# A change to a kernel

A Trainium2 kernel in Tile for eight cores. Each change is traced through the code before it is run; then its result is given, and at the end why.

## The inputs

From the reference program:

~~~python
D_MODEL = 1024
BATCH = 1
SEQ = 512
DEPTH = 1
N_MEM = 256
D_MIX = D_MODEL
POOL_WIDTH = D_MIX // 2
POOL_WINDOWS = (2, 4, 8, 16)
POOL_GROUPS = len(POOL_WINDOWS)
POOL_GROUP_DIM = POOL_WIDTH // POOL_GROUPS
SGU_WIDTH = D_MIX - POOL_WIDTH
SGU_HEADS = 4
SGU_HEAD_DIM = SGU_WIDTH // SGU_HEADS
CHUNK = 128
D_IN_PROJ = POOL_WIDTH + 2 * SGU_WIDTH
XATTN_HEADS = 4
XATTN_HEAD_DIM = D_MODEL // XATTN_HEADS
D_FF = 2816
CONV_WIDTH = 3
EPS = 1e-6
ATTN_HEADS = 8
HEAD_DIM = 64
ATTN_WIDTH = ATTN_HEADS * HEAD_DIM
CONV_WIDTH_2 = D_MODEL - ATTN_WIDTH
CONV_KERNEL = 31
FFN_KERNEL = 3
BLOCK_Q = 128
IN_WIDTH = 3 * ATTN_WIDTH + 2 * CONV_WIDTH_2
_drawn_inputs = setup_float32
def setup_float32(seed=0):
    out = dict(first_inputs(seed))
    for name, value in second_inputs(seed + 1).items():
        if name != "x":
            out[name + "_2"] = value
    return out
def setup_float32(seed=0):
    import zlib
    import numpy as np
    out = dict(_drawn_inputs(seed))
    spreads = {}
    factors = {'sgu_g': 3.735,
     'sgu_b': 2.856,
     'norm_xattn_g': 8.0,
     'mem_norm_g': 7.955,
     'conv_b': 4.377,
     'norm1_g_2': 5.606,
     'q_norm_g_2': 8.0,
     'k_norm_g_2': 8.0,
     'conv_dw_b_2': 8.0,
     'conv_ln_g_2': 24.484,
     'conv_ln_b_2': 47.431,
     'norm2_g_2': 5.4,
     'ffn_dw_b_2': 31.167,
     'norm_ffn_g': 3.893}
    for name, (base, spread) in spreads.items():
        noise = np.random.default_rng([zlib.crc32(name.encode()), seed]).standard_normal(out[name].shape)
        drawn = base * np.exp(spread * noise) if base else spread * noise
        out[name] = __import__('jax').numpy.asarray(drawn.astype(out[name].dtype))
    for name, factor in factors.items():
        out[name] = (out[name] * factor).astype(out[name].dtype)
    return out
def setup_inputs():
    return {k: jnp.asarray(v).astype(jnp.bfloat16) for k, v in setup_float32(0).items()}
~~~

## The kernel

This version passes the check below. Parts that the changes do not touch are left out, as marked.

~~~python
import numpy as np
import ml_dtypes
import concourse.bass as bass
from concourse import mybir
BF = mybir.dt.bfloat16
F16 = mybir.dt.float16
F32 = mybir.dt.float32
I32 = mybir.dt.int32
A = mybir.ActivationFunctionType
O = mybir.AluOpType
AX = mybir.AxisListType
G = [list(range(8))]
EPS = 1e-6
C8 = ("core_a", "core_b", "hbm")
def input_shard_spec():
    return {
        "wk": (None, None, C8),
        "wv": (None, None, C8),
        "w_down": (None, C8, None),
        "w_down_2": (None, C8, None),
    }
def _tables():
# ... lines 23 to 35 left out
def kernel(tc, ins, outs):
    nc = tc.nc
    out = outs[0]
    PE, V, S, P, Q = nc.tensor, nc.vector, nc.scalar, nc.gpsimd, nc.sync
# ... lines 40 to 47 left out
    ):
        r_kv = sb.tile([128, 8, 768], F16, name="r_kv")
        r_h = [sb.tile([128, 2048], F16, name=f"r_h{i}") for i in range(2)]
        r_rs = sb.tile([128, 8, 64], F32, name="r_rs")
        r_dn = [sb.tile([128, 8, 2, 64], F16, name=f"r_dn{i}") for i in range(4)]
        r_at = sb.tile([64, 8, 64], F16, name="r_at")
        r_cv = sb.tile([128, 8, 64], F16, name="r_cv")
        r_m = sb.tile([128, 8, 8], F32, name="r_m")
# ... lines 56 to 58 left out
            def gather(dst, src, pat=None):
                n = len(src.shape)
                f = " ".join("abcd"[: n - 1])
                pat = pat or f"R p {f} -> S p R {f}"
                sem = sems.pop()
                inc = cc.remote_dma_broadcast_einops(dst, src, remote_sem=sem, repeat=pat)
                cc.wait_inc(sem, inc, acquire=[dst])
            def alltoall(dst, src):
                n = len(src.shape)
                f = " ".join("abcd"[: n - 2])
                sem = sems.pop()
                inc = cc.remote_dma_broadcast_einops(
                    dst, src, remote_sem=sem, rearrange=f"R p S {f} -> S p R {f}")
                cc.wait_inc(sem, inc, acquire=[dst])
            _body(tc, nc, ins, out, sb, wk, pp, gather, alltoall, d_core, d_mask, d_sq,
                  r_kv, r_h, r_rs, r_dn, r_at, r_cv, r_m)
def _body(tc, nc, ins, out, sb, wk, pp, gather, alltoall, d_core, d_mask, d_sq,
# ... lines 76 to 80 left out
    PE, V, S, P, Q = nc.tensor, nc.vector, nc.scalar, nc.gpsimd, nc.sync
    def psum(shape, dt=F32):
        return pp.tile(shape, dt, name="bank", tag="bank")
    def mm(o, l, r, s, e, pin=False, **k):
        i = PE.matmul(o, lhsT=l, rhs=r, start=s, stop=e, **k)
        if pin:
            tc.keep_in_program_order(i)
    def pin(i):
        return tc.keep_in_program_order(i)
# ... lines 90 to 95 left out
    w_in = [sb.tile([128, 8, 512], BF, name=f"w_in{i}") for i in range(3)]
    w_v, w_p, w_u = w_in
    def load_in(eng, i):
        c = (1024, 0, 512)[i]
        for h in range(2):
            eng.dma_start(out=w_in[i][:, 4 * h:4 * h + 4, :],
                          in_=ins["w_in"][0, 512 * h:512 * h + 512, c:c + 512].rearrange("(k p) f -> p k f", p=128))
    va = sb.tile([32, 128], BF, name="va")
    sqt = sb.tile([128, 256], BF, name="sqt")
    S.dma_start(out=sqt[:], in_=d_sq[:, :])
    for i, n in enumerate(["norm_mix_g", "mem_norm_g", "norm_xattn_g"]):
        S.dma_start(out=va[8 * i:8 * i + 8, :], in_=rows(ins[n][0]))
    S.dma_start(out=va[24:28, :], in_=rows(ins["sgu_g"][0]))
    S.dma_start(out=va[28:32, :], in_=rows(ins["pool_scale"][0]))
    load_in(S, 0)
    xa = p1.tile([128, 1024], BF, name="xa")
    xh = p1.tile([16, 1024], BF, name="xh")
# ... lines 113 to 120 left out
    core = p1.tile([128, 257], F32, name="core")
    P.dma_start(out=core[:], in_=d_core[bass.ds(ppid, 1), :].broadcast_to([128, 257]))
    swt = p1.tile([64, 4, 128], BF, name="swt")
    sw = ins["sgu_w"][0]
    P.dma_start(out=swt[:, :, 0:64], in_=sw[:, bass.ds(ppar * 64, 64), bass.ds(ppar * 64, 64)].rearrange("h t s -> t h s"))
    P.dma_start(out=swt[:, :, 64:128], in_=sw[:, bass.ds(ppar * 64, 64), bass.ds((1 - ppar) * 64, 64)].rearrange("h t s -> t h s"))
    mskt = p1.tile([64, 128], BF, name="mskt")
    P.dma_start(out=mskt[:], in_=d_mask[bass.ds(ppar, 1), :, :].rearrange("o t s -> (o t) s"))
    sgb = p1.tile([128, 4, 64], BF, name="sgb")
    P.dma_start(out=sgb[:], in_=ins["sgu_b"][0:1, :, bass.ds(ppar * 64, 64)].broadcast_to([128, 4, 64]))
    pw = p1.tile([128, 4, 128], BF, name="pw")
    P.dma_start(out=pw[:], in_=ins["pool_w"][0].rearrange("g c d -> c g d"))
    va1 = sb.tile([34, 128], BF, name="va1")
    V.memset(va1[:], 0.0)
    vb = sb.tile([33, 128], BF, name="vb")
    V.memset(vb[:], 0.0)
    cv = p1.tile([4, 3, 384], BF, name="cv")
# ... lines 138 to 155 left out
    def some(n):
        for _ in range(n):
            o, i = small.pop(0)
            Q.dma_start(out=o, in_=i)
    memt = p1.tile([128, 2, 1024], BF, name="memt")
    Q.dma_start(out=memt[:], in_=ins["mem"][0].rearrange("(b p) f -> p b f", p=128))
    w_k = p1.tile([128, 8, 128], BF, name="w_k")
    Q.dma_start(out=w_k[:], in_=ins["wk"][0].rearrange("(k p) f -> p k f", p=128))
    w_v2 = p1.tile([128, 8, 128], BF, name="w_v2")
    Q.dma_start(out=w_v2[:], in_=ins["wv"][0].rearrange("(k p) f -> p k f", p=128))
    some(2)
    def big(n, tag=None):
        w = sb.tile([128, 8, 1024], BF, name=n, tag=tag or n)
        for i in range(2):
            Q.dma_start(out=w[:, 4 * i:4 * i + 4, :],
                        in_=ins[n][0, 512 * i:512 * i + 512, :].rearrange("(k p) f -> p k f", p=128))
            some(3)
        return w
# ... lines 174 to 177 left out
    for i in range(2):
        w = sb.tile([128, 4, 1024], BF, name=f"wo{i}", tag=f"w_in{i}")
        Q.dma_start(out=w[:], in_=ins["wo"][0, 512 * i:512 * i + 512, :].rearrange("(k p) f -> p k f", p=128))
        w_o.append(w)
    def load_up(up, i):
        if i == 0:
            wt_ = sb.tile([128, 2, 8, 352], BF, name="wu0", tag="w_out")
            wu = [wt_[:, g] for g in range(2)]
        else:
            wu = [sb.tile([128, 8, 352], BF, name=f"wu{i}{g}", tag=f"w_in{g}") for g in range(2)]
            for t in wu:
                after_ag(t[0:1, 0, 0:1])
            wu = [t[:] for t in wu]
        for g in range(2):
            Q.dma_start(out=wu[g], in_=ins[up][0, :, bass.ds(pid * 352 + g * 2816, 352)].rearrange("(k p) f -> p k f", p=128))
        return wu
    def load_dn(dn, i):
        wd = sb.tile([128, 3, 1024], BF, name=f"wd{i}", tag=["w_in2", "wd1"][i])
        after_ag(wd[0:1, 0, 0:1])
        Q.dma_start(out=wd[:, 0:2, :], in_=ins[dn][0, 0:256, :].rearrange("(k p) f -> p k f", p=128))
        Q.dma_start(out=wd[0:96, 2, :], in_=ins[dn][0, 256:352, :])
        return wd
    def after_ag(ap):
        V.tensor_copy(ap, r_rs[0:1, 0, 0:1])
    wu1 = load_up("w_up", 0)
    identh = sb.tile([128, 128], F16, name="identh")
    identf = sb.tile([128, 128], F32, name="identf")
    V.tensor_copy(identh[:], identb)
    V.tensor_copy(identf[:], identb)
    ntri = sb.tile([128, 128], F16, name="ntri")
    nones = sb.tile([128, 128], F16, name="nones")
    V.tensor_copy(ntri[:], sqt[:, 128:256])
    V.memset(nones[:], -1.0)
    nident = sb.tile([128, 128], F16, name="nident")
    V.tensor_scalar(out=nident[:], in0=identb, scalar1=-1.0, scalar2=None, op0=O.mult)
    onesf = sb.tile([128, 128], F32, name="onesf")
    V.memset(onesf[:], 1.0)
    onesb = sb.tile([128, 128], BF, name="onesb")
    V.memset(onesb[:], 1.0)
    onesh = sb.tile([128, 128], F16, name="onesh")
    V.memset(onesh[:], 1.0)
    def mm_(o, l, r, s, e):
        return PE.matmul(o, lhsT=l, rhs=r, start=s, stop=e)
    def warm(n):
        t = psum([128, 512])
        for i in range(n):
            tc.keep_in_program_order(mm_(t[:], onesb[:], wz[:], True, True))
    wz = sb.tile([128, 512], BF, name="wz")
# ... lines 226 to 229 left out
    ga = sb.tile([128, 32], F32, name="ga")
# ... lines 231 to 233 left out
    def rsqrt(dst, src, shape, scale, eps=EPS, rows=slice(0, 128)):
        m, y, a = (wk.tile(shape, F32, name=f"rs_{c}")[rows] for c in "mya")
        ii = wk.tile(shape, I32, name="rs_i")[rows]
        V.tensor_scalar(out=m, in0=src, scalar1=scale, scalar2=eps, op0=O.mult, op1=O.add)
        V.tensor_scalar(out=ii, in0=m.bitcast(I32), scalar1=1, scalar2=None, op0=O.arith_shift_right)
        V.tensor_scalar(out=y.bitcast(I32), in0=ii, scalar1=-1.0, scalar2=float(0x5f3759df), op0=O.mult, op1=O.add)
        for it in range(2):
            V.tensor_tensor(a, y, y, op=O.mult)
            V.scalar_tensor_tensor(out=a, in0=a, scalar=-0.5, in1=m, op0=O.mult, op1=O.mult)
            V.scalar_tensor_tensor(out=(dst if it == 1 else y), in0=a, scalar=1.5, in1=y, op0=O.add, op1=O.mult)
    def bc(ap, n):
        return ap.unsqueeze(2).broadcast_to([ap.shape[0], ap.shape[1], n])
    def bcm(ap, k):
        return ap.unsqueeze(1).broadcast_to([ap.shape[0], k, ap.shape[1]])
    def pair(pool, name, n=64, dt=F32, tag=None):
        return [pool.tile([128, 4, n], dt, name=f"{name}{i}", tag=f"{tag or name}{i}") for i in range(2)]
    def table(func, after):
        t = wk.tile([128, 1], F32, name="tbl")
        S.activation(t[0:after.shape[0]], after[:, 0:1], func, scale=0.0)
    def hsl(i):
        return slice(4 * i, 4 * i + 4)
    table(A.Gelu, onesf)
    junk = p1.tile([128, 1024], BF, name="junk")
    ssa = sb.tile([128, 2], F32, name="ssa")
# ... lines 258 to 260 left out
    rsa = sb.tile([128, 2], F32, name="rsa")
# ... lines 262 to 277 left out
    V.tensor_scalar(out=rsa[0:16, 1:2], in0=rsa[0:16, 1:2], scalar1=core[0:16, 0:1], scalar2=None, op0=O.mult)
# ... lines 279 to 281 left out
    XA = [(xgh[0], k) for k in range(4)] + [(xgl[0], k) for k in range(4)] + \
# ... lines 283 to 286 left out
    vg = p1.tile([128, 512], F32, name="vg")
    S.activation(vg[:], pv[:], A.Gelu, scale=rsa[:, 0:1])
    st = sb.tile([128, 6], F32, name="st")
    V.bn_stats(st[:], vg[:])
    mv = sb.tile([128, 2], F32, name="mv")
    V.bn_aggr(mv[:], st[:])
    rv = sb.tile([128, 1], F32, name="rv")
    rsqrt(rv[:], mv[:, 1:2], [128, 1], 1.0)
    nmv = sb.tile([128, 1], F32, name="nmv")
    V.scalar_tensor_tensor(out=nmv[:], in0=mv[:, 0:1], scalar=-1.0, in1=rv[:], op0=O.mult, op1=O.mult)
    vh = p1.tile([128, 512], F16, name="vh")
    vl = p1.tile([128, 512], F16, name="vl")
    S.activation(vh[:], vg[:], A.Identity, scale=rv[:, 0:1], bias=nmv[:, 0:1])
    V.tensor_scalar(out=vg[:], in0=vg[:], scalar1=rv[:, 0:1], scalar2=nmv[:, 0:1], op0=O.mult, op1=O.add)
    V.tensor_tensor(vl[:], vg[:], vh[:], op=O.subtract)
    dg = p1.tile([128, 80], F32, name="dg")
    V.tensor_scalar(out=dg[0:64, 16:80], in0=identf[0:64, 0:64], scalar1=rsa[0:64, 0:1], scalar2=None, op0=O.mult)
    V.tensor_scalar(out=dg[0:16, 0:16], in0=identf[0:16, 0:16], scalar1=rsa[0:16, 1:2], scalar2=None, op0=O.mult)
# ... lines 305 to 307 left out
    rb = p1.tile([128, 80], F32, name="rb")
# ... lines 309 to 313 left out
    swT = p1.tile([128, 4, 64], BF, name="swT")
# ... lines 315 to 323 left out
    wk32 = p1.tile([128, 8, 128], F32, name="wk32")
    wkh = p1.tile([128, 8, 128], F16, name="wkh")
    wkl = p1.tile([128, 8, 128], F16, name="wkl")
    wvg = p1.tile([128, 8, 128], F16, name="wvg")
# ... lines 328 to 331 left out
    ssm = sb.tile([128, 2], F32, name="ssm")
    for b in range(2):
        tc.keep_in_program_order(S.activation(junk[:], memt[:, b, :], A.Square, accum_out=ssm[:, b:b + 1]))
    rsm = sb.tile([128, 2], F32, name="rsm")
# ... lines 336 to 342 left out
    p32 = p1.tile([128, 4, 80], F32, name="p32")
    V.tensor_tensor(p32[:], ppp[:], bcm(rb[:], 4), op=O.mult)
    s2 = p1.tile([128, 4, 80], F32, name="s2")
    s4 = p1.tile([128, 4, 80], F32, name="s4")
    s8 = p1.tile([128, 4, 80], F32, name="s8")
# ... lines 348 to 350 left out
    d32 = p1.tile([128, 4, 64], F32, name="d32")
# ... lines 352 to 358 left out
    dh = p1.tile([128, 4, 64], F16, name="dh")
    dl = p1.tile([128, 4, 64], F16, name="dl")
    S.copy(dh[:], d32[:])
    V.tensor_tensor(dl[:], d32[:], dh[:], op=O.subtract)
    u32 = p1.tile([128, 4, 64], F32, name="u32")
# ... lines 364 to 367 left out
    dgm = p1.tile([128, 2, 128], F32, name="dgm")
    prm = psum([128, 2, 128])
    for b in range(2):
        V.tensor_scalar(out=dgm[:, b], in0=identf[:], scalar1=rsm[:, b:b + 1], scalar2=None, op0=O.mult)
        mm(prm[:, b], onesf[:], dgm[:, b], True, True)
    rmb = p1.tile([128, 256], F32, name="rmb")
    V.tensor_copy(rmb[:], prm[:].rearrange("p b t -> p (b t)"))
    s_kv = p1.tile([128, 768], F16, name="s_kv")
# ... lines 376 to 391 left out
    z32 = p1.tile([128, 4, 64], F32, name="z32")
# ... lines 393 to 396 left out
    yl = pair(p1, "yl", 64, F16)
    def split(hi, lo, src):
        S.copy(hi[:], src[:])
        V.tensor_tensor(lo[:], src[:], hi[:], op=O.subtract)
# ... lines 401 to 404 left out
    def wsel(w, k):
        return w[k // 4][:, k % 4, :] if isinstance(w, list) else w[:, k, :]
    def proj(w, *acts):
        ps = [psum([128, 4, 64]) for _ in range(2)]
        for kh in range(2):
            for m in range(8):
                for ai, act in enumerate(acts):
                    for k in range(4):
                        mm(ps[m // 4][:, m % 4, :], wsel(w, 4 * kh + k)[:, 128 * m:128 * m + 128], act[kh][:, k, :],
                           kh == 0 and m % 4 == 0 and ai == 0 and k == 0, kh == 1 and ai == len(acts) - 1 and k == 3,
                           skip_group_check=True)
        return ps
    def sumsq(h32, pool_, name):
        q = pair(wk, "sq", 64, BF)
        ps = psum([128, 64])
        for i in range(2):
            S.activation(q[i][:], h32[i][:], A.Square)
            for k in range(4):
                mm(ps[:], onesb[:], q[i][:, k, :], i == 0 and k == 0, i == 1 and k == 3)
        return ps
    k32 = p1.tile([128, 256], F32, name="k32")
# ... lines 426 to 440 left out
    ga1 = sb.tile([128, 34], F32, name="ga1")
    V.tensor_copy(ga1[:], pva1[:])
    g_ffn, g_fin, g_n1, g_n2 = (ga1[:, 8 * i:8 * i + 8] for i in range(4))
    gqk = sb.tile([64, 1], F32, name="gqk")
    V.tensor_tensor(gqk[:], ga1[0:64, 32:33], ga1[0:64, 33:34], op=O.mult)
    gqk = gqk[:, 0:1]
    pvb = psum([128, 34], BF)
    PE.transpose(pvb[:, 0:33], vb[:], identb[0:33, 0:33])
    gb = sb.tile([128, 33], F32, name="gb")
    V.tensor_copy(gb[:], pvb[:, 0:33])
    lnh = sb.tile([128, 16], F16, name="lnh")
    V.tensor_scalar(out=lnh[:], in0=gb[:, 17:33], scalar1=0.5, scalar2=None, op0=O.mult)
    W = (128, 128, 96)
    pcv = psum([128, 9, 4], BF)
# ... lines 455 to 457 left out
    gc = sb.tile([128, 9, 4], F32, name="gc")
    V.tensor_copy(gc[:], pcv[:])
    pss = sumsq(h1, p1, "h1")
    pq = proj(w_q, ah, al)
    rq = p1.tile([128, 64], F32, name="rq")
# ... lines 463 to 467 left out
        V.scalar_tensor_tensor(out=q32[i][:], in0=pq[i][:], scalar=1.0 / 16, in1=bcm(rq[:], 4), op0=O.mult, op1=O.mult)
        split(qh[i], ql[i], q32[i])
    nmx = sb.tile([128, 2], F32, name="nmx")
    sme = sb.tile([128, 2], F32, name="sme")
    rse = sb.tile([128, 2], F32, name="rse")
    e16 = [p1.tile([128, 256], F16, name=f"e16{i}") for i in range(2)]
    prT = [p1.tile([128, 2, 128], F16, name=f"prT{i}") for i in range(2)]
# ... lines 475 to 493 left out
        V.tensor_scalar(out=e16[hp][:], in0=e16[hp][:], scalar1=rse[:, c], scalar2=None, op0=O.mult)
# ... lines 495 to 513 left out
    p2cm = tc.sbuf_pool(name="p2", bufs=1, reuse_waits="tile")
    p2 = p2cm.__enter__()
    def send_h(i, h32, g):
        for hf in range(2):
            s = p2.tile([128, 4, 64], F16, name=f"s_h{i}{hf}")
            V.tensor_tensor(s[:], h32[hf][:], bc(g[:, hsl(hf)], 64), op=O.mult)
            gather(rh2[hf], s[:], "R p k t -> S p k R t")
        ps = sumsq(h32, p2, f"x{i}")
        s_rs = p2.tile([128, 64], F32, name=f"s_rs{i}")
        rsqrt(s_rs[:], ps[:], [128, 64], 1.0 / 1024)
        gather(r_rs[:], s_rs[:])
    hs = [p2.tile([128, 514], F16, name=f"hs{i}") for i in range(4)]
    for t in hs:
        P.memset(t[:, 0:2], 0.0)
    def ffn(i, wu, wd, first, done):
        rr = r_rs
        rbc = rr[:].rearrange("p r t -> p (r t)")
        def conv(eng, h_, t, w, j, g):
            c = gc[0:w, 3 * g + j]
            S.activation(t[0:w], h_[0:w, 2:514], A.Identity, scale=c[:, 2:3], bias=c[:, 3:4])
            if eng is P:
                for k in (1, 0):
                    u = wk.tile([128, 512], F16, name=f"cu{k}")
                    S.activation(u[0:w], h_[0:w, k:k + 512], A.Copy, scale=c[:, k:k + 1])
                    P.tensor_tensor(t[0:w], t[0:w], u[0:w], op=O.add)
                return t
            for k in (1, 0):
                eng.scalar_tensor_tensor(out=t[0:w], in0=h_[0:w, k:k + 512], scalar=c[:, k:k + 1], in1=t[0:w],
                                         op0=O.mult, op1=O.add)
            return t
        act = []
        for j in range(3):
# ... lines 546 to 553 left out
            a_ = p2.tile([128, 512], F16, name=f"act{j}")
            tg = p2.tile([128, 512], F16, name=f"tg{j % 2}")
            hg_ = hs[2 * (j % 2)]
            V.tensor_tensor(hg_[0:w, 2:514], pu_[0][0:w, :], rbc[0:w], op=O.mult)
            if first:
                conv(V, hg_, tg, w, j, 0)
                S.activation(tg[0:w], tg[0:w], A.Silu)
                tv = p2.tile([128, 512], F16, name=f"tv{j % 2}")
                hv_ = hs[2 * (j % 2) + 1]
                V.tensor_tensor(hv_[0:w, 2:514], pu_[1][0:w, :], rbc[0:w], op=O.mult)
                conv(V if j == 2 else P, hv_, tv, w, j, 1)
                V.tensor_tensor(a_[0:w], tg[0:w], tv[0:w], op=O.mult)
            else:
                conv(V, hg_, tg, w, j, 2)
                vr = wk.tile([128, 512], F16, name="vr")
                V.tensor_tensor(vr[0:w], pu_[1][0:w, :], rbc[0:w], op=O.mult)
                S.activation(tg[0:w], tg[0:w], A.Silu)
                V.tensor_tensor(a_[0:w], tg[0:w], vr[0:w], op=O.mult)
            act.append(a_)
        pd = [psum([128, 8, 64]) for _ in range(8)]
        sd = [p2.tile([128, 8, 2, 64], F16, name=f"s_dn{pc_}") for pc_ in range(4)]
        def down(m, j):
            w = W[j]
            mm(pd[m][:], wd[0:w, j, 128 * m:128 * m + 128], act[j][0:w], j == 0, j == 2)
# ... lines 578 to 580 left out
        for m in range(8):
            for j in range(2 if m < 6 else 0, 3):
                down(m, j)
            if m % 2:
                V.tensor_copy(sd[m // 2][:, :, 1, :], pd[m][:])
                alltoall(r_dn[m // 2][:], sd[m // 2][:])
            else:
                S.copy(sd[m // 2][:, :, 0, :], pd[m][:])
# ... lines 589 to 593 left out
    w_i2 = sb.tile([128, 8, 5, 64], BF, name="w_i2")
# ... lines 595 to 597 left out
    w_o2 = sb.tile([128, 8, 1024], BF, name="w_o2", tag="wq")
# ... lines 599 to 602 left out
    id2 = sb.tile([128, 64], BF, name="id2")
    V.tensor_tensor(id2[:], sqt[:, 0:64], sqt[:, 64:128], op=O.add)
    dgd = sb.tile([128, 16, 64], BF, name="dgd")
    for j in range(16):
        tc.keep_in_program_order(P.tensor_scalar(out=dgd[:, j, :], in0=id2[:], scalar1=gb[:, j:j + 1], scalar2=None, op0=O.mult))
    wd2 = load_dn("w_down_2", 1)
    res = [psum([128, 4, 64]) for _ in range(2)]
    def reduce1(pc_, rd):
        for r in range(8):
            mm(res[pc_ // 2][:, 2 * (pc_ % 2):2 * (pc_ % 2) + 2, :], identh[:], rd[:, r], r == 0, r == 7, skip_group_check=True)
    ffn(0, wu1, wd1, True, reduce1)
    h3 = pair(p2, "h3")
    gg = sb.tile([128, 8], F32, name="gg")
    V.tensor_tensor(gg[:], g_fin, g_n1, op=O.mult)
    hg = pair(p2, "hg")
    g1s = sb.tile([128, 8, 2], BF, name="g1s")
# ... lines 619 to 622 left out
    for i in range(2):
        V.tensor_tensor(h3[i][:], res[i][:], h2[i][:], op=O.add)
        s = p2.tile([128, 4, 64], F16, name=f"s_h1{i}")
# ... lines 626 to 632 left out
    am = p2.tile([128, 1], F32, name="am")
    V.tensor_scalar(out=am[:], in0=pcl[:, 0:1], scalar1=1.0 / 1024, scalar2=EPS, op0=O.mult, op1=O.add)
    V.tensor_scalar(out=am[:], in0=am[:], scalar1=EPS * 1024, scalar2=None, op0=O.mult)
    V.tensor_tensor(am[:], am[:], pcl[:, 1:2], op=O.add)
    s_m = p2.tile([128, 8], F32, name="s_m")
    V.memset(s_m[:], 0.0)
    V.tensor_scalar(out=s_m[:, 1:2], in0=am[:], scalar1=1.0 / 1024, scalar2=None, op0=O.mult)
    rsqrt(s_m[:, 0:1], am[:], [128, 1], 1.0 / 1024, 0.0)
    gather(r_m[:], s_m[:])
    rcol = p2.tile([128, 2, 4], F32, name="rcol")
# ... lines 643 to 645 left out
    rhalf = p2.tile([128, 4], F32, name="rhalf")
    V.tensor_scalar(out=rhalf[:], in0=rcol[:, 0, :], scalar1=0.5, scalar2=None, op0=O.mult)
    def in2(g0, n):
        ps = [psum([128, 2, n, 64]) for _ in range(2)]
        for kh in range(2):
            for b in range(4):
                for k in range(4):
                    mm(ps[b // 2][:, b % 2], r_h[kh][:, 512 * k + 128 * b:512 * k + 128 * b + 128],
                       w_i2[:, 4 * kh + k, g0:g0 + n], kh == 0 and b % 2 == 0 and k == 0, kh == 1 and k == 3,
                       skip_group_check=True)
        return ps
    pvab = in2(2, 3)
    pqk = in2(0, 2)
    vt = p2.tile([128, 4, 64], F16, name="vt")
    th = [p2.tile([128, 2, 64], F32, name=f"th{i}") for i in range(2)]
    cg = [p2.tile([128, 2, 64], F16, name=f"cg{i}") for i in range(2)]
    for i in range(2):
        for b in range(2):
            S.activation(th[i][:, b], pvab[i][:, b, 2, :], A.Tanh, scale=rhalf[:, 2 * i + b:2 * i + b + 1])
        V.scalar_tensor_tensor(out=th[i][:], in0=th[i][:], scalar=1.0, in1=pvab[i][:, :, 1, :], op0=O.add, op1=O.mult)
        V.tensor_tensor(cg[i][:], th[i][:], bc(rhalf[:, 2 * i:2 * i + 2], 64), op=O.mult)
    table(A.Softplus, th[1][:, 1])
    sqk = [p2.tile([128, 4, 64], F32, name=f"sqk{i}") for i in range(2)]
    ssq = p2.tile([128, 8], F32, name="ssq")
    for i in range(2):
        S.activation(sqk[i][:], pqk[i][:].rearrange("p b t d -> p (b t) d"), A.Square)
        pin(V.tensor_reduce(ssq[:, 4 * i:4 * i + 4], sqk[i][:], axis=AX.X, op=O.add))
    ssm2 = p2.tile([128, 4, 2], F32, name="ssm2")
    V.scalar_tensor_tensor(out=ssm2[:], in0=bc(rcol[:, 1, :], 2), scalar=64.0 * EPS,
                           in1=ssq[:].rearrange("p (b t) -> p b t", t=2), op0=O.mult, op1=O.add)
    rqk = p2.tile([128, 8], F32, name="rqk")
    rsqrt(rqk[:], ssm2[:].rearrange("p b t -> p (b t)"), [128, 8], 1.0 / 64, 0.0)
    qkn = [p2.tile([128, 4, 64], F16, name=f"qkn{i}") for i in range(2)]
    for i in range(2):
        V.tensor_tensor(qkn[i][:], pqk[i][:].rearrange("p b t d -> p (b t) d"), bc(rqk[:, 4 * i:4 * i + 4], 64), op=O.mult)
    pct = psum([128, 4, 128], F16)
    for b in range(4):
        for d in range(2):
            PE.transpose(pct[64 * d:64 * d + 64, b, :], cg[b // 2][:, b % 2, :], identh[:])
    cpad = p2.tile([128, 544], F16, name="cpad")
    P.memset(cpad[:, 0:30], 0.0)
    P.memset(cpad[:, 540:544], 0.0)
    S.copy(cpad[0:64, 30:542], pct[0:64].rearrange("p b t -> p (b t)"))
    V.tensor_copy(cpad[64:128, 29:541], pct[64:128].rearrange("p b t -> p (b t)"))
    for i in range(2):
        V.tensor_tensor(vt[:, 2 * i:2 * i + 2], pvab[i][:, :, 0, :], bc(rcol[:, 0, 2 * i:2 * i + 2], 64), op=O.mult)
    qT = p2.tile([64, 512], F16, name="qT")
    kT = p2.tile([64, 512], F16, name="kT")
    pqt = [psum([64, 4, 128], F16) for _ in range(2)]
    for b in range(4):
        for t in range(2):
            PE.transpose(pqt[t][:, b, :], qkn[b // 2][:, 2 * (b % 2) + t, :], identh[:])
    S.copy(kT[:], pqt[1][:].rearrange("p b t -> p (b t)"))
    V.tensor_scalar(out=qT[:], in0=pqt[0][:].rearrange("p b t -> p (b t)"), scalar1=gqk, scalar2=0.125, op0=O.mult, op1=O.mult)
    pcv = psum([128, 512])
    for j in range(16):
        mm(pcv[64:128, :], dgd[:, j, :], cpad[:, 2 * j:2 * j + 512], j == 0, j == 15)
    hi = slice(64, 128)
    s_cv = p2.tile([128, 8, 64], F16, name="s_cv")
    S.activation(s_cv[hi], pcv[hi].rearrange("p (s t) -> p s t", s=8), A.Identity, bias=gb[hi, 16:17])
    alltoall(r_cv[hi], s_cv[hi])
    pf = sumsq(h3, p2, "h3")
    rf = p2.tile([128, 64], F32, name="rf")
    rsqrt(rf[:], pf[:], [128, 64], 1.0 / 1024)
    x2 = pair(p2, "x2")
    for i in range(2):
        V.tensor_tensor(hg[i][:], h3[i][:], bc(g_fin[:, hsl(i)], 64), op=O.mult)
        V.tensor_tensor(x2[i][:], hg[i][:], bcm(rf[:], 4), op=O.mult)
    pzs, sps, sls = [], [], []
    for j in range(4):
        n = 512 - 128 * j
        ps = psum([128, 512])
        mm(ps[:, 0:n], kT[:, 128 * j:128 * j + 128], qT[:, 128 * j:512], True, False, skip_group_check=True)
        pzs.append(ps)
    for j in range(4):
        n = 512 - 128 * j
        sp = p2.tile([128, 512], F16, name=f"sp{j}")
        sf = p2.tile([128, 512], F32, name=f"sf{j}")
        S.activation(sf[:, 0:n], pzs[j][:, 0:n], A.Softplus)
        if n > 128:
            V.tensor_copy(sp[:, 128:n], sf[:, 128:n])
        P.affine_select(out=sp[:, 0:128], in_=sf[:, 0:128], pattern=[[1, 128]], base=0, channel_multiplier=-1,
                        compare_op=O.is_gt, fill=0.0)
        sl = p2.tile([128, 512], F16, name=f"sl{j}")
        V.tensor_tensor(sl[:, 0:n], sf[:, 0:n], sp[:, 0:n], op=O.subtract)
        sps.append(sp)
        sls.append(sl)
    table(A.Exp, sf[:])
    pat = psum([128, 512])
    wts = []
    for j in range(4):
        n = 512 - 128 * j
        mm(pzs[j][:, 0:n], ntri[:], sps[j][:, 0:n], False, False, skip_group_check=True)
        mm(pzs[j][:, 0:n], nident[:], sls[j][:, 0:n], False, j == 3, skip_group_check=True)
        for j2 in range(j + 1, 4):
            n2 = 512 - 128 * j2
            mm(pzs[j][:, 128 * (j2 - j):n], nones[:], sps[j2][:, 0:n2], False, j2 == 3, skip_group_check=True)
        wt = p2.tile([128, 512], F16, name=f"wt{j}")
        V.tensor_scalar(out=pzs[j][:, 0:128], in0=pzs[j][:, 0:128], scalar1=0.0, scalar2=None, op0=O.min)
        S.activation(wt[:, 0:n], pzs[j][:, 0:n], A.Exp)
        P.affine_select(out=wt[:, 0:128], in_=wt[:, 0:128], pattern=[[1, 128]], base=0, channel_multiplier=-1,
                        compare_op=O.is_gt, fill=0.0)
        wts.append(wt)
    for j in range(4):
        n = 512 - 128 * j
        mm(pat[0:64, 128 * j:512], vt[:, j, :], wts[j][:, 0:n], j == 0, j == 3, skip_group_check=True)
    s_at = p2.tile([64, 8, 64], F16, name="s_at")
    S.copy(s_at[:], pat[0:64].rearrange("p (s t) -> p s t", s=8))
    alltoall(r_at[0:64], s_at[:])
    pmn = psum([128, 64])
    for r in range(8):
        mm(pmn[hi, :], onesh[hi, 0:64], r_cv[hi, r, :], r == 0, r == 7)
    mean = p2.tile([128, 64], F16, name="mean")
    V.tensor_scalar(out=mean[hi], in0=pmn[hi], scalar1=1.0 / 512, scalar2=None, op0=O.mult)
    xc = p2.tile([128, 8, 64], F16, name="xc")
    V.tensor_tensor(xc[hi], r_cv[hi], bcm(mean[hi], 8), op=O.subtract)
    xq = p2.tile([128, 8, 64], BF, name="xq")
    V.tensor_tensor(xq[hi], xc[hi], xc[hi], op=O.mult)
    pvr = psum([128, 64])
    for r in range(8):
        mm(pvr[hi, :], onesb[hi, 0:64], xq[hi, r, :], r == 0, r == 7)
    warm(6)
    rl = p2.tile([128, 64], F32, name="rl")
    rsqrt(rl[hi], pvr[hi], [128, 64], 1.0 / 512, rows=hi)
    rl16 = p2.tile([128, 64], F16, name="rl16")
    V.tensor_copy(rl16[hi], rl[hi])
    V.tensor_tensor(xc[hi], xc[hi], bcm(rl16[hi], 8), op=O.mult)
    V.tensor_tensor(xc[hi], xc[hi], bc(lnh[hi, 0:8], 64), op=O.mult)
    V.tensor_tensor(xc[hi], xc[hi], bc(lnh[hi, 8:16], 64), op=O.add)
    tl = p2.tile([128, 8, 64], F16, name="tl")
    S.activation(tl[hi], xc[hi], A.Tanh)
    cvn = p2.tile([128, 8, 64], F16, name="cvn")
    V.scalar_tensor_tensor(out=cvn[hi], in0=tl[hi], scalar=1.0, in1=xc[hi], op0=O.add, op1=O.mult)
    table(A.Silu, tl[hi, 0])
    def half_proj(pl, src):
        ps = [psum([128, 4, 64]) for _ in range(2)]
        for m in range(8):
            for r in range(8):
                mm(ps[m // 4][:, m % 4, :], w_o2[pl, r, 128 * m:128 * m + 128], src[pl, r, :], r == 0, r == 7)
        return ps
    pxc = half_proj(hi, cvn)
    for i in range(2):
        V.tensor_tensor(x2[i][:], pxc[i][:], x2[i][:], op=O.add)
    px = half_proj(slice(0, 64), r_at)
    x3 = pair(p2, "x3")
    x3h = pair(p2, "x3h", 64, F16)
    for i in range(2):
        V.tensor_tensor(x3[i][:], px[i][:], x2[i][:], op=O.add)
        P.tensor_copy(x3h[i][:], x3[i][:])
    send_h(2, x3, g_n2)
    def finish(pc_, rd):
        pt = psum([64, 2, 128])
        for m in range(2):
            mt = 2 * pc_ + m
            for r in range(8):
                mm(pt[:, m, :], rd[:, r, m, :], identh[:], r == 0, False)
            mm(pt[:, m, :], x3h[mt // 4][:, mt % 4, :], identh[:], False, True)
        s_o = p2.tile([64, 256], BF, name=f"s_o{pc_}")
        V.tensor_copy(s_o[:], pt[:].rearrange("p m f -> p (m f)"))
        gather(r_o[pc_], s_o[:])
        (Q, S)[pc_ % 2].dma_start(out=out[0, :, 256 * pc_:256 * pc_ + 256].rearrange("(r p) f -> p r f", p=64), in_=r_o[pc_])
    ffn(2, wu2, wd2, False, finish)
    p2cm.__exit__(None, None, None)
~~~

## The check

Each version is built for the chip and then run in the instruction-level simulator with its race detector on. The run must end, and the outputs must be finite and agree with the reference within bounds. A version can fail by a data race, a semaphore race, a deadlock, NaN or inf, wrong values, a read of memory that it has not written, or a refusal by the build. The simulator fills memory that was never written with NaN and refuses most reads of bytes that still belong to an earlier tile. Tile gives a tile its slot at its first write; tiles of one tag take their slots in the order in which the code first writes them, while other ready work may be reordered; a deadlock over slots is found when the kernel is built.

## Change 1, to the kernel above

~~~diff
--- before.py
+++ after.py
@@ -457,6 +457,12 @@
             PE.transpose(pcv[:, 3 * g + j, :], cv[:, g, 128 * j:128 * j + 128], identb[0:4, 0:4])
     gc = sb.tile([128, 9, 4], F32, name="gc")
     V.tensor_copy(gc[:], pcv[:])
+    id2 = sb.tile([128, 64], BF, name="id2")
+    V.tensor_tensor(id2[:], sqt[:, 0:64], sqt[:, 64:128], op=O.add)
+    dgd = sb.tile([128, 16, 64], BF, name="dgd")
+    for j in range(16):
+        P.tensor_scalar(out=dgd[:, j, :], in0=id2[:], scalar1=gb[:, j:j + 1], scalar2=None, op0=O.mult)
+    wd2 = load_dn("w_down_2", 1)
     pss = sumsq(h1, p1, "h1")
     pq = proj(w_q, ah, al)
     rq = p1.tile([128, 64], F32, name="rq")
@@ -528,20 +534,20 @@
     def ffn(i, wu, wd, first, done):
         rr = r_rs
         rbc = rr[:].rearrange("p r t -> p (r t)")
-        def conv(eng, h_, t, w, j, g):
+        def conv(h_, t, w, j, g):
             c = gc[0:w, 3 * g + j]
-            S.activation(t[0:w], h_[0:w, 2:514], A.Identity, scale=c[:, 2:3], bias=c[:, 3:4])
-            if eng is P:
-                for k in (1, 0):
-                    u = wk.tile([128, 512], F16, name=f"cu{k}")
-                    S.activation(u[0:w], h_[0:w, k:k + 512], A.Copy, scale=c[:, k:k + 1])
-                    P.tensor_tensor(t[0:w], t[0:w], u[0:w], op=O.add)
-                return t
+            pin(V.tensor_scalar(out=t[0:w], in0=h_[0:w, 2:514], scalar1=c[:, 2:3], scalar2=c[:, 3:4], op0=O.mult, op1=O.add))
             for k in (1, 0):
-                eng.scalar_tensor_tensor(out=t[0:w], in0=h_[0:w, k:k + 512], scalar=c[:, k:k + 1], in1=t[0:w],
-                                         op0=O.mult, op1=O.add)
-            return t
-        act = []
+                pin(V.scalar_tensor_tensor(out=t[0:w], in0=h_[0:w, k:k + 512], scalar=c[:, k:k + 1], in1=t[0:w],
+                                           op0=O.mult, op1=O.add))
+        def conv_ap(h_, t, w, j, g):
+            c = gc[0:w, 3 * g + j]
+            pin(S.activation(t[0:w], h_[0:w, 2:514], A.Identity, scale=c[:, 2:3], bias=c[:, 3:4]))
+            for k in (1, 0):
+                u = wk.tile([128, 512], F16, name=f"cu{k}")
+                pin(S.activation(u[0:w], h_[0:w, k:k + 512], A.Copy, scale=c[:, k:k + 1]))
+                P.tensor_tensor(t[0:w], t[0:w], u[0:w], op=O.add)
+        act, late = [], []
         for j in range(3):
             w = W[j]
             pu_ = [psum([128, 512]) for _ in range(2)]
@@ -553,28 +559,26 @@
                        kh == 0 and k == 0, kh == 1 and k == 3, pin=True, skip_group_check=True)
             a_ = p2.tile([128, 512], F16, name=f"act{j}")
             tg = p2.tile([128, 512], F16, name=f"tg{j % 2}")
-            hg_ = hs[2 * (j % 2)]
-            V.tensor_tensor(hg_[0:w, 2:514], pu_[0][0:w, :], rbc[0:w], op=O.mult)
+            tv = p2.tile([128, 512], F16, name=f"tv{j % 2}")
+            hg_, hv_ = hs[2 * (j % 2)], hs[2 * (j % 2) + 1]
+            pin(V.tensor_tensor(hg_[0:w, 2:514], pu_[0][0:w, :], rbc[0:w], op=O.mult))
+            conv(hg_, tg, w, j, 0 if first else 2)
+            pin(S.activation(tg[0:w], tg[0:w], A.Silu))
+            if late:
+                late.pop(0)()
             if first:
-                conv(V, hg_, tg, w, j, 0)
-                S.activation(tg[0:w], tg[0:w], A.Silu)
-                tv = p2.tile([128, 512], F16, name=f"tv{j % 2}")
-                hv_ = hs[2 * (j % 2) + 1]
-                V.tensor_tensor(hv_[0:w, 2:514], pu_[1][0:w, :], rbc[0:w], op=O.mult)
-                conv(V if j == 2 else P, hv_, tv, w, j, 1)
-                V.tensor_tensor(a_[0:w], tg[0:w], tv[0:w], op=O.mult)
+                pin(V.tensor_tensor(hv_[0:w, 2:514], pu_[1][0:w, :], rbc[0:w], op=O.mult))
+                (conv if j == 2 else conv_ap)(hv_, tv, w, j, 1)
             else:
-                conv(V, hg_, tg, w, j, 2)
-                vr = wk.tile([128, 512], F16, name="vr")
-                V.tensor_tensor(vr[0:w], pu_[1][0:w, :], rbc[0:w], op=O.mult)
-                S.activation(tg[0:w], tg[0:w], A.Silu)
-                V.tensor_tensor(a_[0:w], tg[0:w], vr[0:w], op=O.mult)
+                pin(V.tensor_tensor(tv[0:w], pu_[1][0:w, :], rbc[0:w], op=O.mult))
+            late.append(lambda a_=a_, tg=tg, tv=tv, w=w: pin(V.tensor_tensor(a_[0:w], tg[0:w], tv[0:w], op=O.mult)))
             act.append(a_)
+        late.pop(0)()
         pd = [psum([128, 8, 64]) for _ in range(8)]
         sd = [p2.tile([128, 8, 2, 64], F16, name=f"s_dn{pc_}") for pc_ in range(4)]
         def down(m, j):
             w = W[j]
-            mm(pd[m][:], wd[0:w, j, 128 * m:128 * m + 128], act[j][0:w], j == 0, j == 2)
+            mm(pd[m][:], wd[0:w, j, 128 * m:128 * m + 128], act[j][0:w], j == 0, j == 2, pin=True)
         for m in range(6):
             for j in range(2):
                 down(m, j)
@@ -582,10 +586,10 @@
             for j in range(2 if m < 6 else 0, 3):
                 down(m, j)
             if m % 2:
-                V.tensor_copy(sd[m // 2][:, :, 1, :], pd[m][:])
+                pin(V.tensor_copy(sd[m // 2][:, :, 1, :], pd[m][:]))
                 alltoall(r_dn[m // 2][:], sd[m // 2][:])
             else:
-                S.copy(sd[m // 2][:, :, 0, :], pd[m][:])
+                pin(S.copy(sd[m // 2][:, :, 0, :], pd[m][:]))
         for pc_ in range(4):
             done(pc_, r_dn[pc_])
     send_h(0, h2, g_ffn)
@@ -600,12 +604,6 @@
     Q.dma_start(out=w_o2[0:64], in_=ins["w_out_2"][0, 0:512, :].rearrange("(k p) f -> p k f", p=64))
     Q.dma_start(out=w_o2[64:128], in_=ins["w_out_2"][0, 512:1024, :].rearrange("(k p) f -> p k f", p=64))
     wu2 = load_up("w_up_2", 1)
-    id2 = sb.tile([128, 64], BF, name="id2")
-    V.tensor_tensor(id2[:], sqt[:, 0:64], sqt[:, 64:128], op=O.add)
-    dgd = sb.tile([128, 16, 64], BF, name="dgd")
-    for j in range(16):
-        tc.keep_in_program_order(P.tensor_scalar(out=dgd[:, j, :], in0=id2[:], scalar1=gb[:, j:j + 1], scalar2=None, op0=O.mult))
-    wd2 = load_dn("w_down_2", 1)
     res = [psum([128, 4, 64]) for _ in range(2)]
     def reduce1(pc_, rd):
         for r in range(8):
@@ -645,125 +643,132 @@
             V.tensor_copy(rcol[64 * d:64 * d + 64, j, :], r_m[64 * d:64 * d + 64, d::2, j])
     rhalf = p2.tile([128, 4], F32, name="rhalf")
     V.tensor_scalar(out=rhalf[:], in0=rcol[:, 0, :], scalar1=0.5, scalar2=None, op0=O.mult)
-    def in2(g0, n):
-        ps = [psum([128, 2, n, 64]) for _ in range(2)]
-        for kh in range(2):
-            for b in range(4):
-                for k in range(4):
-                    mm(ps[b // 2][:, b % 2], r_h[kh][:, 512 * k + 128 * b:512 * k + 128 * b + 128],
-                       w_i2[:, 4 * kh + k, g0:g0 + n], kh == 0 and b % 2 == 0 and k == 0, kh == 1 and k == 3,
-                       skip_group_check=True)
-        return ps
-    pvab = in2(2, 3)
-    pqk = in2(0, 2)
-    vt = p2.tile([128, 4, 64], F16, name="vt")
+    def in2(ps, kh, g0, n):
+        for b in range(4):
+            for k in range(4):
+                mm(ps[b // 2][:, b % 2], r_h[kh][:, 512 * k + 128 * b:512 * k + 128 * b + 128],
+                   w_i2[:, 4 * kh + k, g0:g0 + n], kh == 0 and b % 2 == 0 and k == 0, kh == 1 and k == 3,
+                   pin=True, skip_group_check=True)
+    pvab = [psum([128, 2, 3, 64]) for _ in range(2)]
+    pqk = [psum([128, 2, 2, 64]) for _ in range(2)]
+    for kh in range(2):
+        in2(pvab, kh, 2, 3)
+        in2(pqk, kh, 0, 2)
+    tok = lambda t: t[:].rearrange("p b t d -> p (b t) d")
     th = [p2.tile([128, 2, 64], F32, name=f"th{i}") for i in range(2)]
     cg = [p2.tile([128, 2, 64], F16, name=f"cg{i}") for i in range(2)]
     for i in range(2):
         for b in range(2):
-            S.activation(th[i][:, b], pvab[i][:, b, 2, :], A.Tanh, scale=rhalf[:, 2 * i + b:2 * i + b + 1])
-        V.scalar_tensor_tensor(out=th[i][:], in0=th[i][:], scalar=1.0, in1=pvab[i][:, :, 1, :], op0=O.add, op1=O.mult)
-        V.tensor_tensor(cg[i][:], th[i][:], bc(rhalf[:, 2 * i:2 * i + 2], 64), op=O.mult)
-    table(A.Softplus, th[1][:, 1])
+            pin(S.activation(th[i][:, b], pvab[i][:, b, 2, :], A.Tanh, scale=rhalf[:, 2 * i + b:2 * i + b + 1]))
+        pin(V.scalar_tensor_tensor(out=th[i][:], in0=th[i][:], scalar=1.0, in1=pvab[i][:, :, 1, :], op0=O.add, op1=O.mult))
+        pin(V.tensor_tensor(cg[i][:], th[i][:], bc(rhalf[:, 2 * i:2 * i + 2], 64), op=O.mult))
+    pct = psum([128, 4, 128], F16)
+    for b in range(4):
+        for d in range(2):
+            pin(PE.transpose(pct[64 * d:64 * d + 64, b, :], cg[b // 2][:, b % 2, :], identh[:]))
     sqk = [p2.tile([128, 4, 64], F32, name=f"sqk{i}") for i in range(2)]
     ssq = p2.tile([128, 8], F32, name="ssq")
     for i in range(2):
-        S.activation(sqk[i][:], pqk[i][:].rearrange("p b t d -> p (b t) d"), A.Square)
+        pin(S.activation(sqk[i][:], tok(pqk[i]), A.Square))
         pin(V.tensor_reduce(ssq[:, 4 * i:4 * i + 4], sqk[i][:], axis=AX.X, op=O.add))
+    cpad = p2.tile([128, 544], F16, name="cpad")
+    P.memset(cpad[:, 0:30], 0.0)
+    P.memset(cpad[:, 540:544], 0.0)
+    pin(S.copy(cpad[0:64, 30:542], pct[0:64].rearrange("p b t -> p (b t)")))
+    pin(V.tensor_copy(cpad[64:128, 29:541], pct[64:128].rearrange("p b t -> p (b t)")))
+    table(A.Softplus, sqk[1][:, 0])
     ssm2 = p2.tile([128, 4, 2], F32, name="ssm2")
-    V.scalar_tensor_tensor(out=ssm2[:], in0=bc(rcol[:, 1, :], 2), scalar=64.0 * EPS,
-                           in1=ssq[:].rearrange("p (b t) -> p b t", t=2), op0=O.mult, op1=O.add)
+    pin(V.scalar_tensor_tensor(out=ssm2[:], in0=bc(rcol[:, 1, :], 2), scalar=64.0 * EPS,
+                               in1=ssq[:].rearrange("p (b t) -> p b t", t=2), op0=O.mult, op1=O.add))
     rqk = p2.tile([128, 8], F32, name="rqk")
     rsqrt(rqk[:], ssm2[:].rearrange("p b t -> p (b t)"), [128, 8], 1.0 / 64, 0.0)
     qkn = [p2.tile([128, 4, 64], F16, name=f"qkn{i}") for i in range(2)]
     for i in range(2):
-        V.tensor_tensor(qkn[i][:], pqk[i][:].rearrange("p b t d -> p (b t) d"), bc(rqk[:, 4 * i:4 * i + 4], 64), op=O.mult)
-    pct = psum([128, 4, 128], F16)
-    for b in range(4):
-        for d in range(2):
-            PE.transpose(pct[64 * d:64 * d + 64, b, :], cg[b // 2][:, b % 2, :], identh[:])
-    cpad = p2.tile([128, 544], F16, name="cpad")
-    P.memset(cpad[:, 0:30], 0.0)
-    P.memset(cpad[:, 540:544], 0.0)
-    S.copy(cpad[0:64, 30:542], pct[0:64].rearrange("p b t -> p (b t)"))
-    V.tensor_copy(cpad[64:128, 29:541], pct[64:128].rearrange("p b t -> p (b t)"))
-    for i in range(2):
-        V.tensor_tensor(vt[:, 2 * i:2 * i + 2], pvab[i][:, :, 0, :], bc(rcol[:, 0, 2 * i:2 * i + 2], 64), op=O.mult)
+        pin(V.tensor_tensor(qkn[i][:], tok(pqk[i]), bc(rqk[:, 4 * i:4 * i + 4], 64), op=O.mult))
+    pcv = psum([128, 512])
+    def conv31(j0, j1):
+        for j in range(j0, j1):
+            mm(pcv[64:128, :], dgd[:, j, :], cpad[:, 2 * j:2 * j + 512], j == 0, j == 15, pin=True)
+    conv31(0, 5)
     qT = p2.tile([64, 512], F16, name="qT")
     kT = p2.tile([64, 512], F16, name="kT")
     pqt = [psum([64, 4, 128], F16) for _ in range(2)]
     for b in range(4):
         for t in range(2):
-            PE.transpose(pqt[t][:, b, :], qkn[b // 2][:, 2 * (b % 2) + t, :], identh[:])
-    S.copy(kT[:], pqt[1][:].rearrange("p b t -> p (b t)"))
-    V.tensor_scalar(out=qT[:], in0=pqt[0][:].rearrange("p b t -> p (b t)"), scalar1=gqk, scalar2=0.125, op0=O.mult, op1=O.mult)
-    pcv = psum([128, 512])
-    for j in range(16):
-        mm(pcv[64:128, :], dgd[:, j, :], cpad[:, 2 * j:2 * j + 512], j == 0, j == 15)
+            pin(PE.transpose(pqt[t][:, b, :], qkn[b // 2][:, 2 * (b % 2) + t, :], identh[:]))
+    pin(S.copy(kT[:], pqt[1][:].rearrange("p b t -> p (b t)")))
+    pin(V.tensor_scalar(out=qT[:], in0=pqt[0][:].rearrange("p b t -> p (b t)"), scalar1=gqk, scalar2=0.125,
+                        op0=O.mult, op1=O.mult))
+    conv31(5, 9)
+    vt = p2.tile([128, 4, 64], F16, name="vt")
+    for i in range(2):
+        pin(V.tensor_tensor(vt[:, 2 * i:2 * i + 2], pvab[i][:, :, 0, :], bc(rcol[:, 0, 2 * i:2 * i + 2], 64), op=O.mult))
+    pzs, sps, sls = [], [], []
+    for j in range(4):
+        n = 512 - 128 * j
+        ps = psum([128, 512])
+        mm(ps[:, 0:n], kT[:, 128 * j:128 * j + 128], qT[:, 128 * j:512], True, False, pin=True, skip_group_check=True)
+        pzs.append(ps)
+    conv31(9, 16)
+    for j in range(4):
+        n = 512 - 128 * j
+        sp = p2.tile([128, 512], F16, name=f"sp{j}")
+        sf = p2.tile([128, 512], F32, name=f"sf{j}")
+        pin(S.activation(sf[:, 0:n], pzs[j][:, 0:n], A.Softplus))
+        if n > 128:
+            pin(V.tensor_copy(sp[:, 128:n], sf[:, 128:n]))
+        P.affine_select(out=sp[:, 0:128], in_=sf[:, 0:128], pattern=[[1, 128]], base=0, channel_multiplier=-1,
+                        compare_op=O.is_gt, fill=0.0)
+        sl = p2.tile([128, 512], F16, name=f"sl{j}")
+        pin(V.tensor_tensor(sl[:, 0:n], sf[:, 0:n], sp[:, 0:n], op=O.subtract))
+        sps.append(sp)
+        sls.append(sl)
+    table(A.Exp, sf[:])
     hi = slice(64, 128)
     s_cv = p2.tile([128, 8, 64], F16, name="s_cv")
-    S.activation(s_cv[hi], pcv[hi].rearrange("p (s t) -> p s t", s=8), A.Identity, bias=gb[hi, 16:17])
+    pin(V.tensor_scalar(out=s_cv[hi], in0=pcv[hi].rearrange("p (s t) -> p s t", s=8), scalar1=gb[hi, 16:17], scalar2=None,
+                        op0=O.add))
     alltoall(r_cv[hi], s_cv[hi])
+    pat = psum([128, 512])
+    wts = []
+    for j in range(4):
+        n = 512 - 128 * j
+        mm(pzs[j][:, 0:n], ntri[:], sps[j][:, 0:n], False, False, pin=True, skip_group_check=True)
+        mm(pzs[j][:, 0:n], nident[:], sls[j][:, 0:n], False, j == 3, pin=True, skip_group_check=True)
+        for j2 in range(j + 1, 4):
+            n2 = 512 - 128 * j2
+            mm(pzs[j][:, 128 * (j2 - j):n], nones[:], sps[j2][:, 0:n2], False, j2 == 3, pin=True, skip_group_check=True)
+        wt = p2.tile([128, 512], F16, name=f"wt{j}")
+        pin(V.tensor_scalar(out=pzs[j][:, 0:128], in0=pzs[j][:, 0:128], scalar1=0.0, scalar2=None, op0=O.min))
+        pin(S.activation(wt[:, 0:n], pzs[j][:, 0:n], A.Exp))
+        P.affine_select(out=wt[:, 0:128], in_=wt[:, 0:128], pattern=[[1, 128]], base=0, channel_multiplier=-1,
+                        compare_op=O.is_gt, fill=0.0)
+        wts.append(wt)
     pf = sumsq(h3, p2, "h3")
     rf = p2.tile([128, 64], F32, name="rf")
     rsqrt(rf[:], pf[:], [128, 64], 1.0 / 1024)
     x2 = pair(p2, "x2")
     for i in range(2):
-        V.tensor_tensor(hg[i][:], h3[i][:], bc(g_fin[:, hsl(i)], 64), op=O.mult)
-        V.tensor_tensor(x2[i][:], hg[i][:], bcm(rf[:], 4), op=O.mult)
-    pzs, sps, sls = [], [], []
-    for j in range(4):
-        n = 512 - 128 * j
-        ps = psum([128, 512])
-        mm(ps[:, 0:n], kT[:, 128 * j:128 * j + 128], qT[:, 128 * j:512], True, False, skip_group_check=True)
-        pzs.append(ps)
-    for j in range(4):
-        n = 512 - 128 * j
-        sp = p2.tile([128, 512], F16, name=f"sp{j}")
-        sf = p2.tile([128, 512], F32, name=f"sf{j}")
-        S.activation(sf[:, 0:n], pzs[j][:, 0:n], A.Softplus)
-        if n > 128:
-            V.tensor_copy(sp[:, 128:n], sf[:, 128:n])
-        P.affine_select(out=sp[:, 0:128], in_=sf[:, 0:128], pattern=[[1, 128]], base=0, channel_multiplier=-1,
-                        compare_op=O.is_gt, fill=0.0)
-        sl = p2.tile([128, 512], F16, name=f"sl{j}")
-        V.tensor_tensor(sl[:, 0:n], sf[:, 0:n], sp[:, 0:n], op=O.subtract)
-        sps.append(sp)
-        sls.append(sl)
-    table(A.Exp, sf[:])
-    pat = psum([128, 512])
-    wts = []
-    for j in range(4):
-        n = 512 - 128 * j
-        mm(pzs[j][:, 0:n], ntri[:], sps[j][:, 0:n], False, False, skip_group_check=True)
-        mm(pzs[j][:, 0:n], nident[:], sls[j][:, 0:n], False, j == 3, skip_group_check=True)
-        for j2 in range(j + 1, 4):
-            n2 = 512 - 128 * j2
-            mm(pzs[j][:, 128 * (j2 - j):n], nones[:], sps[j2][:, 0:n2], False, j2 == 3, skip_group_check=True)
-        wt = p2.tile([128, 512], F16, name=f"wt{j}")
-        V.tensor_scalar(out=pzs[j][:, 0:128], in0=pzs[j][:, 0:128], scalar1=0.0, scalar2=None, op0=O.min)
-        S.activation(wt[:, 0:n], pzs[j][:, 0:n], A.Exp)
-        P.affine_select(out=wt[:, 0:128], in_=wt[:, 0:128], pattern=[[1, 128]], base=0, channel_multiplier=-1,
-                        compare_op=O.is_gt, fill=0.0)
-        wts.append(wt)
-    for j in range(4):
-        n = 512 - 128 * j
-        mm(pat[0:64, 128 * j:512], vt[:, j, :], wts[j][:, 0:n], j == 0, j == 3, skip_group_check=True)
-    s_at = p2.tile([64, 8, 64], F16, name="s_at")
-    S.copy(s_at[:], pat[0:64].rearrange("p (s t) -> p s t", s=8))
-    alltoall(r_at[0:64], s_at[:])
+        P.tensor_tensor(hg[i][:], h3[i][:], bc(g_fin[:, hsl(i)], 64), op=O.mult)
+        P.tensor_tensor(x2[i][:], hg[i][:], bcm(rf[:], 4), op=O.mult)
     pmn = psum([128, 64])
     for r in range(8):
-        mm(pmn[hi, :], onesh[hi, 0:64], r_cv[hi, r, :], r == 0, r == 7)
+        mm(pmn[hi, :], onesh[hi, 0:64], r_cv[hi, r, :], r == 0, r == 7, pin=True)
     mean = p2.tile([128, 64], F16, name="mean")
-    V.tensor_scalar(out=mean[hi], in0=pmn[hi], scalar1=1.0 / 512, scalar2=None, op0=O.mult)
+    pin(V.tensor_scalar(out=mean[hi], in0=pmn[hi], scalar1=1.0 / 512, scalar2=None, op0=O.mult))
     xc = p2.tile([128, 8, 64], F16, name="xc")
     V.tensor_tensor(xc[hi], r_cv[hi], bcm(mean[hi], 8), op=O.subtract)
     xq = p2.tile([128, 8, 64], BF, name="xq")
     V.tensor_tensor(xq[hi], xc[hi], xc[hi], op=O.mult)
+    for j in range(4):
+        n = 512 - 128 * j
+        mm(pat[0:64, 128 * j:512], vt[:, j, :], wts[j][:, 0:n], j == 0, j == 3, pin=True, skip_group_check=True)
+    s_at = p2.tile([64, 8, 64], F16, name="s_at")
+    pin(S.copy(s_at[:], pat[0:64].rearrange("p (s t) -> p s t", s=8)))
+    alltoall(r_at[0:64], s_at[:])
     pvr = psum([128, 64])
     for r in range(8):
-        mm(pvr[hi, :], onesb[hi, 0:64], xq[hi, r, :], r == 0, r == 7)
+        mm(pvr[hi, :], onesb[hi, 0:64], xq[hi, r, :], r == 0, r == 7, pin=True)
     warm(6)
     rl = p2.tile([128, 64], F32, name="rl")
     rsqrt(rl[hi], pvr[hi], [128, 64], 1.0 / 512, rows=hi)
@@ -773,7 +778,7 @@
     V.tensor_tensor(xc[hi], xc[hi], bc(lnh[hi, 0:8], 64), op=O.mult)
     V.tensor_tensor(xc[hi], xc[hi], bc(lnh[hi, 8:16], 64), op=O.add)
     tl = p2.tile([128, 8, 64], F16, name="tl")
-    S.activation(tl[hi], xc[hi], A.Tanh)
+    pin(S.activation(tl[hi], xc[hi], A.Tanh))
     cvn = p2.tile([128, 8, 64], F16, name="cvn")
     V.scalar_tensor_tensor(out=cvn[hi], in0=tl[hi], scalar=1.0, in1=xc[hi], op0=O.add, op1=O.mult)
     table(A.Silu, tl[hi, 0])
@@ -783,14 +788,14 @@
             for r in range(8):
                 mm(ps[m // 4][:, m % 4, :], w_o2[pl, r, 128 * m:128 * m + 128], src[pl, r, :], r == 0, r == 7)
         return ps
+    px = half_proj(slice(0, 64), r_at)
     pxc = half_proj(hi, cvn)
     for i in range(2):
-        V.tensor_tensor(x2[i][:], pxc[i][:], x2[i][:], op=O.add)
-    px = half_proj(slice(0, 64), r_at)
+        V.tensor_tensor(x2[i][:], px[i][:], x2[i][:], op=O.add)
     x3 = pair(p2, "x3")
     x3h = pair(p2, "x3h", 64, F16)
     for i in range(2):
-        V.tensor_tensor(x3[i][:], px[i][:], x2[i][:], op=O.add)
+        V.tensor_tensor(x3[i][:], pxc[i][:], x2[i][:], op=O.add)
         P.tensor_copy(x3h[i][:], x3[i][:])
     send_h(2, x3, g_n2)
     def finish(pc_, rd):
@@ -804,5 +809,6 @@
         V.tensor_copy(s_o[:], pt[:].rearrange("p m f -> p (m f)"))
         gather(r_o[pc_], s_o[:])
         (Q, S)[pc_ % 2].dma_start(out=out[0, :, 256 * pc_:256 * pc_ + 256].rearrange("(r p) f -> p r f", p=64), in_=r_o[pc_])
+    warm(5)
     ffn(2, wu2, wd2, False, finish)
     p2cm.__exit__(None, None, None)
~~~

### Trace

1. The diff, in order.
 - `id2`, `dgd` and `wd2 = load_dn("w_down_2", 1)` move from after `send_h(0, h2, g_ffn)` to just after `gc`. They touch pool `sb`, tag `wd1`, `sqt`, `gb` and, through `after_ag`, `r_rs`. The `keep_in_program_order` on `dgd` goes.
 - `ffn`: `conv` is split into `conv` and `conv_ap`; the final product is deferred through `late`; `tv` replaces `vr`; many pins are added.
 - Down projection: pins on the matmuls and on the copies.
 - `in2` takes its banks as arguments. `pct`, `cpad`, `pcv`, `pqt`, `vt`, `pzs`, `s_cv`, `pat` and the `pf` group change places, with pins. `s_cv` goes from S to V; `hg` and `x2` go from V to P.
 - `px` now comes before `pxc`; `warm(5)` precedes the second `ffn`.

2. Moved `id2` and `dgd`: is each operand written by then? `sqt` comes from `S.dma_start(out=sqt[:], in_=d_sq[:, :])` near the top. `V.tensor_copy(gb[:], pvb[:, 0:33])` stands a few lines above the new place, and `gb[:, j:j + 1]` for j = 0, 8, 15 lies within 33 columns. P reads and writes only SBUF here. The 16 instructions write disjoint `dgd[:, j, :]`, so losing the order is harmless.

3. Moved `load_dn`: it calls `after_ag(wd[0:1, 0, 0:1])`, whose body is `V.tensor_copy(ap, r_rs[0:1, 0, 0:1])`. Who writes `r_rs` before that? The printed writer is `gather(r_rs[:], s_rs[:])` in `send_h`, which broadcasts and then does `cc.wait_inc(sem, inc, acquire=[dst])`. The first call is `send_h(0, h2, g_ffn)`. It stands after `p2cm.__enter__()`, well below the new place of `load_dn`; `send_h` is not even defined there.
 Formerly the copy followed `send_h(0, ...)`, so partition 0, r = 0, t = 0 had arrived and been acquired. Now, in trace order, the copy comes first. The other early calls do not help: `load_up("w_up", 0)` takes the `i == 0` branch, which has no `after_ag`.

4. Could program order still make the copy wait for the gather? Dependencies come from the access history. A read traced before a write gives a write-after-read edge, so the local later acquire follows the read; nothing makes the read follow the gather. The four bytes of `r_rs[0:1, 0, 0:1]` are then NaN fill in a tile never written. The destination, `wd[0:1, 0, 0:1]`, is overwritten later by `Q.dma_start(out=wd[:, 0:2, :], ...)`, so the NaN would not spread through `w_down_2`; the fault is the read itself.

5. Could an omitted line fill `r_rs` earlier? Some lines near its allocation and in the first part are left out. No printed line shows a fill, and the name `after_ag` and the shape (8 ranks by 64 tokens of reciprocal roots) tie the tile to `send_h`. If a fill did exist, the local read would still stand unordered against peers' remote writes of `r_rs`: a peer sends when its own `s_rs` is ready, and the only printed wait, `wait_inc`, comes after this read. That would be a race instead. The first reading remains the printed one.

6. `ffn`, first call: do `tg`/`tv` reuse and `late` clash? j = 0 appends product 0 on tg0, tv0. At j = 1, tg1 is written, Silu done, product 0 is emitted, then tv1 is written. At j = 2, tg0 gets a new tile after product 0 has been emitted, product 1 follows, then tv0; the last `late.pop(0)()` is product 2. The lambda binds `a_`, `tg`, `tv` and `w` as defaults. Each `act[j]` is produced before the pinned `down`. In the second call only `tv` is written by V from `pu_[1]` and `rbc`, one PSUM input, which is legal. `conv_ap` gives P only SBUF tiles. Nothing fails here.

7. PSUM in the attention. Live in order: pvab 2, pqk 2, pct 1, pcv 1, pqt 2, making eight of the eight 2 KiB banks at most. The four `pzs` need slots; pqk is released after `qkn`, pct after `cpad`, pqt after `kT`/`qT`, pvab after `vt`, and all those readers are emitted before `pzs`. Are there pinned cycles? PE does conv31(0,5), the transposes, (5,9), pzs, (9,16); each group's inputs come from earlier code. No cycle appears. `pcv` is one group in its own bank, with start only at j = 0 and stop only at j = 15, so its `first_mm` clears no other group; the Trainium skill's PSUM page confines the clearing to one bank and the quadrants written. In each `pzs`, start is True once and later matmuls add in that bank. The V `min` writes F32, legal in PSUM.

8. Collectives: `r_cv` is still sent before `r_at`. The pinned `pmn` matmuls wait for `r_cv`, and `pat` comes behind them on PE. Every core issues its `s_cv` before that, so no core waits on a peer's `s_at` there. `hg` and `x2` on P read `h3`, `g_fin`, `rf`, all SBUF. `table(A.Softplus, sqk[1][:, 0])` has an operand of [128, 64], written by Square before. `px` + `pxc` hold four banks and the sums commute apart from rounding. These close.

9. Weighing: the only open place is the moved `after_ag`. By program order it reads `r_rs` before any printed write, on every schedule, and well before the feed-forward. A cross-core race on the same bytes is second, and would be first only if a hidden fill existed. The forecast is a failure by reading memory never written.

Verdict before the run: it reads memory that it has not written, or goes out of bounds (chance of passing: 6 in 100).

### Result

The version read memory that it had not written, or went out of bounds.

~~~text
concourse.bass_interp.WorkerFailure: Worker process crashed during simulation: 2 (exit code 1), 5 (exit code 1), 6 (exit code 1), 7 (exit code 1), 8 (exit code 1)
Worker 2 raised RuntimeError: Attempt to read data for sbuf tensor r_rs_109 (id: 9) accessed memory that's uninitialized
(The other workers' errors are in this exception's `raised`, and on stderr.)
~~~

## Trying a fix

Steps 3 and 4 found this fault: the message's r_rs_109 is the tile `r_rs`, and worker 2's uninitialized read is the `after_ag` copy inside the moved `wd2 = load_dn("w_down_2", 1)`. A repair must issue that call after `send_h(0, h2, g_ffn)`; `id2` and `dgd` can stay early.

~~~diff
--- before.py
+++ after.py
@@ -463,5 +463,4 @@
     for j in range(16):
         P.tensor_scalar(out=dgd[:, j, :], in0=id2[:], scalar1=gb[:, j:j + 1], scalar2=None, op0=O.mult)
-    wd2 = load_dn("w_down_2", 1)
     pss = sumsq(h1, p1, "h1")
     pq = proj(w_q, ah, al)
@@ -605,4 +604,5 @@
     Q.dma_start(out=w_o2[64:128], in_=ins["w_out_2"][0, 512:1024, :].rearrange("(k p) f -> p k f", p=64))
     wu2 = load_up("w_up_2", 1)
+    wd2 = load_dn("w_down_2", 1)
     res = [psum([128, 4, 64]) for _ in range(2)]
     def reduce1(pc_, rd):
~~~

The copy again follows the acquiring gather of `r_rs`, as it did in the passing kernel, and the weights still load before the second `ffn` uses them. No tile, tag or byte is added. The crash hid everything after it in the run: the pinned orders and the work moved to P. By the trace these close, but left-out lines and the race detector leave some doubt. Chance of passing: 80 in 100.

The patched version passed the check.

The pass confirms that `after_ag` may read `r_rs` once `send_h(0, h2, g_ffn)` stands before it, and that the pinned orders, the bank use and the work moved to P meet no fault in the check; the patched version was not run on a chip. The patch cures the fault and gives up only the early place of the `w_down_2` load; `id2` and `dgd` stay early. The try's word "must" is too strict: a hoisted load whose delay copy is left out, or reads a buffer already written, would also remove the faulty read. Those forms were not run.

## Why change 1 failed

The deciding rule is a settled fact of the tools: `cc.wait_inc(sem, inc, acquire=[dst])` executes nothing by default and holds this core's later reads and writes of `dst`, not its earlier ones. Before the change the copy stood after `send_h(0, h2, g_ffn)`, so it was such a later read. Change 1 put the copy before the wait and before every printed write of `r_rs`, where nothing makes it wait for the gather.

On a chip (not run) the copied value would do nothing: `Q.dma_start(out=wd[:, 0:2, :], ...)` overwrites that element, and Tile orders that write after the copy. The copy serves only as a delay.

The trace in hindsight. Step 3 decided it, with its remark that `load_up("w_up", 0)` takes the branch without the copy. Recounted: 2 + 2 + 1 + 1 + 2 = 8 banks in step 7, and 2 + 2 = 4 in step 8.

The result settles step 5's doubt about a hidden fill: worker 2 found `r_rs` unwritten. Step 5's fallback race is absent from the patched version, whose copy follows the acquire. Step 9's "on every schedule" goes beyond the evidence, since nothing orders a peer's push with the early read. Step 7 takes eight pool slots although the pool's line is left out; the patched version, which keeps those hunks, shows only that they meet no slot deadlock, not how many slots the pool has.

To carry over. When a call is hoisted, open its helpers and check every buffer they read, even for a dummy delay copy, against the first write or acquire of that buffer: `cc.wait_inc` covers only reads and writes that come after it.
